# A change to a kernel

A Trainium2 kernel in raw Bass. Each change is traced through the code before it is run; then its result is given, and at the end why.

## The inputs

From the reference program:

~~~python
D_MODEL = 1024
BATCH = 1
SEQ = 256
DEPTH = 1
HEAD_DIM = 64
N_BRANCHES = 4
BRANCH_WIDTH = D_MODEL // 4
A_HEADS = BRANCH_WIDTH // HEAD_DIM
A_PATTERNS = ((128, 1), (512, 4), (2048, 16))
A_BLOCK = 128
B_HEADS = BRANCH_WIDTH // HEAD_DIM
B_LATENT = D_MODEL // 16
IDX_HEADS = 8
IDX_DIM = 32
TOPK_MAX = 256
TOPK_DIV = 4
Q_BLOCK = 128
C_HEADS = 4
C_KEY_DIM = 32
C_VAL_DIM = BRANCH_WIDTH // C_HEADS
C_GATE_RANK = 16
C_GATE_TAU = 16.0
C_CHUNK = 64
D_HEADS = 4
D_HEAD_SIZE = BRANCH_WIDTH // D_HEADS
D_DECAY_RANK = 16
D_ICLR_RANK = 16
D_GATE_RANK = 32
D_GN_EPS = 64e-5
D_IN_WIDTH = 3 * BRANCH_WIDTH + D_DECAY_RANK + D_ICLR_RANK + D_GATE_RANK
RPB_BUCKETS = 32
RPB_MAX_DIST = 2048
RPB_HEADS = A_HEADS + B_HEADS
MOE_GROUPS = 4
MOE_PER_GROUP = 8
MOE_EXPERTS = MOE_GROUPS * MOE_PER_GROUP
MOE_TOPK = 2
MOE_HIDDEN = 256
DN_ALPHA = (2 * DEPTH) ** 0.25
DN_BETA = (8 * DEPTH) ** -0.25
LN_EPS = 1e-5
IN_WIDTH = sum(w for _, w in IN_SPLITS)
DEPTH_2 = 2
GRID_W = 64
def setup_inputs(seed=0):
    out = dict(first_inputs(seed))
    for name, value in second_inputs(seed + 1).items():
        if name != "x":
            out[name + "_2"] = value
    return out
def setup_inputs(seed=0):
    import zlib
    import numpy as np
    out = dict(_drawn_inputs(seed))
    spreads = {}
    factors = {'b_kv_gain': 5.534,
     'c_a_up': 2.863,
     'c_norm_gain': 4.887,
     'd_w2': 4.626,
     'd_a0': 6.289,
     'd_k_k': 8.0,
     'd_k_a': 4.491,
     'd_gn_w': 6.473,
     'd_gn_b': 8.0,
     'ln_b': 3.063,
     'router_g_bias': 8.0,
     'router_e_bias': 7.97,
     'ctx_2': 5.646,
     'l0_q_gain_2': 8.0,
     'l0_k_gain_2': 8.0,
     'l0_rpb_2': 8.0,
     'l0_ln1_b_2': 2.796,
     'l0_conv_b_2': 8.0,
     'l0_ln2_b_2': 2.796,
     'l1_cq_gain_2': 8.0,
     'l1_ckv_gain_2': 8.0,
     'l1_w_uq_2': 5.625,
     'l1_ln1_b_2': 2.926,
     'l1_conv_b_2': 36.273,
     'l1_ln2_b_2': 2.868}
    for name, (base, spread) in spreads.items():
        noise = np.random.default_rng([zlib.crc32(name.encode()), seed]).standard_normal(out[name].shape)
        drawn = base * np.exp(spread * noise) if base else spread * noise
        out[name] = __import__('jax').numpy.asarray(drawn.astype(out[name].dtype))
    for name, factor in factors.items():
        out[name] = (out[name] * factor).astype(out[name].dtype)
    return out
~~~

## The kernel

This version passes the check below. Parts that the changes do not touch are left out, as marked.

~~~python
import math
from contextlib import ExitStack
import numpy as np
import concourse.bass as bass
# ... lines 5 to 10 stand in the diff
P = 128
D = 1024
KC = D // P
S = 256
NBANK = 8
RING = 6
SPLIT_RING = 3
BLOCKS = 8
TILE = BLOCKS * P
# ... lines 20 to 22 left out
MLA_SCALE = 96 ** -0.5
TAKEN = -3e38
# ... lines 25 to 30 stand in the diff
CH = 64
NCH = S // CH
# ... lines 33 to 44 left out
IN_BLOCKS = ["iq0", "iq1", "ik", "iw", "ckv", "bq0", "bq1", "small", "dr0", "dr1", "dk0", "dk1", "dv0", "dv1",
             "cq", "ck", "cv0", "cv1", "cg0", "cg1", "aq0", "aq1", "ak0", "ak1", "av0", "av1"]
# ... lines 47 to 53 stand in the diff
    first, at = {}, 0
    for name, n in order:
# ... lines 56 to 70 stand in the diff
        out[name] = (at, n)
        at += n
# ... lines 73 to 88 left out
def build(nc, wall, consts, params, xin, ctxin, rpb_pad, out):
    first, n_tiles, stage_tiles = stream_plan()
    split_order = [first[st] + n for st in SPLIT for n in range(stage_tiles[st])]
# ... lines 92 to 98 stand in the diff
        return t
    with ExitStack() as ctx:
        def sb(name, shape, dtype=F32):
            return ctx.enter_context(nc.sbuf_tensor(name, shape, dtype))
# ... lines 103 to 105 left out
        def sem(name):
            if name not in sems:
                sems[name] = ctx.enter_context(nc.semaphore(name))
            return sems[name]
        ring = sb("ring", [P, RING, TILE])
        w_hi = sb("w_hi", [P, SPLIT_RING, TILE], F32R)
        w_lo = sb("w_lo", [P, SPLIT_RING, TILE], F32R)
# ... lines 113 to 115 left out
        XC = sb("XC", [P, KC, 2 * S])
# ... lines 117 to 119 left out
        BIGR = as_f32r("BIG_f32r", 3 * 4096)
# ... lines 121 to 124 left out
        SV = sb("SV", [P, 96])
        arena_n = 17472
        AR = sb("AR", [P, arena_n])
        ARR = as_f32r("AR_f32r", arena_n)
        ps = [ctx.enter_context(nc.psum_tensor(f"bank{b}", [P, 512], F32))[:, :] for b in range(NBANK)]
        def c_(name):
            o, n = CONST[name]
            return con[:, o:o + n]
# ... lines 133 to 138 left out
            def take_f32r(self, *shape):
                return self.take(*shape, region=self.region_f32r)
# ... lines 141 to 153 left out
        X1 = XC[:, :, 0:S]
# ... lines 155 to 213 left out
        def ln_bufs(n):
            z = Z[:, 0:KC * n].rearrange("p (k t) -> p k t", k=KC)
# ... lines 216 to 233 stand in the diff
        kb = a2.take(4, 512)
        V0 = a2.take(4, 640)
# ... lines 236 to 263 left out
        y1_hi, y1_lo = [BIGR[:, o:o + 2048].rearrange("p (k t) -> p k t", k=KC) for o in (8192, 10240)]
# ... lines 265 to 271 stand in the diff
        w_free = sem("ring_slots_freed")
        w_high = sem("weight_high_parts")
        w_split = sem("weight_tiles_split")
        w_used = sem("split_tiles_used")
# ... lines 276 to 326 left out
        plan = []
        def add(*names):
            plan.extend(names)
# ... lines 330 to 346 left out
        plan.append("ALL_BANKS")
# ... lines 348 to 354 stand in the diff
            + [("l0in", m) for m in range(7, 13)] + [("rope0", m) for m in range(5)] \
# ... lines 356 to 359 left out
        for half, chunks in enumerate((range(UP_A), range(UP_A, FF))):
# ... lines 361 to 369 left out
        for half, chunks in enumerate((range(UP_A), range(UP_A, FF))):
# ... lines 371 to 374 left out
        job, at, uses = {}, 0, [0] * NBANK
        moe_uses = None
        turn = NBANK
        for name in plan:
# ... lines 379 to 381 left out
            if name == "ALL_BANKS":
# ... lines 383 to 388 left out
                continue
# ... lines 390 to 398 stand in the diff
            at += 1
        def bank(eng, name):
            b, use = job[name]
            eng.wait_ge(bank_ready[b], use)
            return ps[b]
        def evacuated(eng, name):
            b, use = job[name]
            eng.wait_ge(bank_free[b], use)
        def frees(ins, name):
            ins.then_inc(bank_free[job[name][0]], 1)
        def bc(ap, n):
            return ap.unsqueeze(1).broadcast_to([ap.shape[0], n, ap.shape[1]])
        block = ctx.enter_context(nc.Block())
        @block.sync
        def _(sp):
            for t in range(RING):
                if t == 1:
# ... lines 416 to 437 stand in the diff
                sp.dma_start(out[k], X1[:, k, :]).then_inc(sem("stored"), 16)
            sp.wait_ge(sem("stored"), 16 * KC)
        @block.gpsimd
        def _(gp_):
            evacuated(gp_, "t5")
            gp_.dma_start(scr_t5, rows8[0:8, :].unsqueeze(1).broadcast_to([8, 16, 512])).then_inc(sem("t5_rows"), 16)
            gp_.wait_ge(sem("t5_rows"), 16)
            for i in range(2):
                for a in range(8):
                    src = bass.AP(scr_t5.tensor, 255 - P * i - 16 * a, [[511, 16], [16 * 512, 8], [1, S]])
                    gp_.dma_start(bias1[16 * a:16 * a + 16, :, i, :], src).then_inc(sem("bias1"), 16)
# ... lines 449 to 460 stand in the diff
                        src = bass.AP(scr_na.tensor, h * CH * 896 + (3 - 2 * i - r) * P + 63,
# ... lines 462 to 474 stand in the diff
                if use > 1:
                    pe.wait_ge(bank_free[b], use - 1)
                return ps[b]
            def mm(o, lhsT, rhs, start=True, stop=True, done=None, **kw):
                ins = nc.tensor.matmul(o, lhsT, rhs, start=start, stop=stop, **kw)
                note(ins, done)
            def note(ins, done):
                if done is not None:
                    ins.then_inc(bank_ready[job[done][0]], 1)
                elif state["pending"] is not None:
                    ins.then_inc(*state["pending"])
                    state["pending"] = None
            def release():
                if state["held"]:
                    free = w_used if state["tile"] in split_at else w_free
                    more = 0
                    if state["pending"] is not None:
                        assert state["pending"][0] is free
                        more = state["pending"][1]
                    state["pending"] = (free, state["held"] + more)
                    state["held"] = 0
            def tile(stage, n):
                t = first[stage] + n
                if t != state["tile"]:
# ... lines 499 to 501 left out
                    if t in split_at:
                        pe.wait_ge(w_split, split_at[t] + 1)
                    else:
                        pe.wait_ge(w_ready[t % RING], 16 * (t // RING + 1))
# ... lines 506 to 509 left out
            def hold(stage, n0, n):
                ws = [tile(stage, n0)]
                for q in range(1, n):
                    t = first[stage] + n0 + q
                    if q < n - 1:
                        pe.wait_ge(w_ready[t % RING], 16 * (t // RING + 1))
# ... lines 516 to 518 left out
            def held_last():
                pe.wait_ge(w_ready[state["tile"] % RING], 16 * (state["tile"] // RING + 1))
# ... lines 521 to 527 left out
            def split_product(o, w, blk, x_hi, x_lo, start, stop, done=None, **kw):
                cs = slice(blk * P, (blk + 1) * P)
                split_sum(o, (w[0][:, cs], w[1][:, cs]), (x_hi, x_lo), start, stop, done, **kw)
# ... lines 531 to 538 left out
            def transpose(o, i, ident, done=None):
                note(nc.tensor.transpose(o, i, ident), done)
# ... lines 541 to 791 left out
                        w = tile("merge", m * 5 + n)
# ... lines 793 to 798 left out
                    w = tile("merge", m * 5 + 4)
# ... lines 800 to 811 left out
            pe.wait_ge(sem("ln_out"), KC)
            router = p_("router").rearrange("p (k n) -> p k n", k=KC)
            for t in range(2):
                b = open_(("rt", t))
# ... lines 816 to 871 stand in the diff
            for kind, n in L0_ORDER:
# ... lines 873 to 882 left out
                elif n == 5:
                    b = open_(("l0in", n))
                    w = tile("l0in", n)
                    for t in range(4):
                        ts = slice(t * P, (t + 1) * P)
                        for k in range(KC):
                            cs = slice(k * P, (k + 1) * P)
                            last = t == 3 and k == KC - 1
# ... lines 891 to 897 left out
                w = tile("l0in", 14 + k // 2)
# ... lines 899 to 910 left out
            for m in range(KC):
                b = open_(("l0out", m))
                split_linear(("l0out", m), "l0out", m * KC, KC, (y0_hi, y0_lo), b, None if m else (sem("y_split"), 0))
# ... lines 914 to 953 left out
                        split_product(b[:, q * S:(q + 1) * S], tile("l1uq", n // BLOCKS), n % BLOCKS, cq_hi[:, k, :],
                                      cq_lo[:, k, :], k == 0, k == 5,
                                      bank_ready[job[("uq", m)][0]] if q and k == 5 else None)
# ... lines 957 to 987 left out
        def _(act):
            seq = [0]
            chain = sem("act_seq")
            def step(ins, name=None):
                if name is None:
                    seq[0] += 1
                    ins.then_inc(chain, 1)
                    act.wait_ge(chain, seq[0])
                else:
                    counts[name] = counts.get(name, 0) + 1
                    ins.then_inc(sem(name), 1)
                    act.wait_ge(sem(name), counts[name])
            counts = {}
            def tell(ins, name):
                counts[name] = counts.get(name, 0) + 1
                ins.then_inc(sem(name), 1)
# ... lines 1004 to 1086 left out
            act.wait_ge(w_ready[3], 16)
# ... lines 1088 to 1206 left out
            act.wait_ge(sem("merged"), KC)
            tell(f(mg_hi[:, KC - 1, :], mergedT[:, KC - 1, :], ACT.Copy), "merged_high")
# ... lines 1209 to 1264 stand in the diff
                h_high(512, 0)(k)
            for n in range(18):
# ... lines 1267 to 1284 left out
                src = b.rearrange("p (a b) -> p a b", a=4) if n == 5 else b[:, :]
# ... lines 1286 to 1318 left out
                def hidden_high(j):
                    act.wait_ge(sem("ff_raw"), l * FF + j + 1)
                    tell(f(u_hi[:, j % HF, 0:n], u_raw[:, j % 2, 0:n], ACT.Copy), "ff_high")
# ... lines 1322 to 1382 left out
        def _(dve):
# ... lines 1384 to 1388 left out
            def low(i, t, r_need):
                dve.wait_ge(w_high, r_need)
                V.tensor_tensor(w_lo[:, i % SPLIT_RING, :], ring[:, t % RING, :],
                                w_hi[:, i % SPLIT_RING, :].bitcast(F32), ALU.subtract).then_inc(w_split, 1)
            def feed(stage, n):
                t = first[stage] + n
                end = split_at[min(t + SPLIT_RING, run_end(t + 1 if t >= 0 else 1)) - 1] + 1
                for i in range(fed[0], end):
                    low(i, split_order[i], i + 1)
                fed[0] = max(fed[0], end)
            def rest(o, x, high):
                return V.tensor_tensor(o, x, high.bitcast(F32), ALU.subtract)
            def step(ins, name=None):
                if name is None:
                    seq[0] += 1
                    ins.then_inc(chain, 1)
                    dve.wait_ge(chain, seq[0])
                else:
                    counts[name] = counts.get(name, 0) + 1
                    ins.then_inc(sem(name), 1)
                    dve.wait_ge(sem(name), counts[name])
            def tell(ins, name):
                counts[name] = counts.get(name, 0) + 1
                ins.then_inc(sem(name), 1)
# ... lines 1413 to 1713 left out
            for m in range(KC):
# ... lines 1715 to 1731 left out
                     "gates_used")
# ... lines 1733 to 1738 stand in the diff
                frees(V.scalar_tensor_tensor(z[:, m, :], X1[:, m, :], ALPHA1, b[:, 0:S], ALU.mult, ALU.add),
# ... lines 1740 to 1743 left out
            def first_max(t, vals, m, eq, incl, oh, w):
                step(V.tensor_scalar(eq, vals, m, None, ALU.is_equal))
# ... lines 1746 to 1762 stand in the diff
                frees(V.tensor_tensor(lg[:, t, :], b[:, 0:36], p_("router_bias"), ALU.add), ("rt", t))
# ... lines 1764 to 1766 left out
                R = [rt[:, t, n, :] for n in range(12)]
# ... lines 1768 to 1776 left out
                step(V.scalar_tensor_tensor(R[5], R[8], 4 * NEG, R[5], ALU.mult, ALU.add))
# ... lines 1778 to 1829 stand in the diff
                step(V.tensor_copy(SV[0:1, 54:55], z[0:1, m, 0:1]), "mean_in")
            feed("l0in", 0)
            layer_norm("b", S, 1e-5)
            def modulate(l, q, n, which):
# ... lines 1834 to 1836 left out
                def chunk(k):
                    if k < KC:
                        dve.wait_ge(sem("ln_out"), nth(which) + (min(2 * k + 2, KC) if which == "b" else k + 1))
# ... lines 1840 to 1943 left out
            def hidden_low(l, j, n):
                dve.wait_ge(sem("ff_high"), l * FF + j + 1)
                tell(rest(u_lo[:, j % HF, 0:n], u_raw[:, j % 2, 0:n], u_hi[:, j % HF, 0:n]), "ff_split")
# ... lines 1947 to 1978 left out
            feed("l1uq", stage_tiles["l1uq"] - 1)
# ... lines 1980 to 1994 left out
            for k in range(KC):
                dve.wait_ge(sem("ln_out"), nth("f") + k + 1)
# ... lines 1997 to 1999 left out
    def put(name, a, rows=P):
# ... lines 2001 to 2004 left out
    half = np.arange(P) // 64
# ... lines 2006 to 2011 left out
    pos = np.arange(S)
# ... lines 2013 to 2056 left out
        for half in range(2):
# ... lines 2058 to 2061 left out
def lay_out(v):
    f32 = np.float32
    def blocks(w, order="mk"):
        kk, mm = w.shape
        b = w.reshape(kk // P, P, mm // P, P)
        b = b.transpose(2, 0, 1, 3) if order == "mk" else b.transpose(0, 2, 1, 3)
        return b.reshape(-1, P, P)
    def tiles(bl):
        n = -(-len(bl) // BLOCKS)
        if len(bl) < n * BLOCKS:
            bl = np.concatenate([bl, np.zeros((n * BLOCKS - len(bl), P, P), f32)])
        return bl.reshape(n, BLOCKS, P, P).transpose(0, 2, 1, 3).reshape(n, P, TILE)
# ... lines 2074 to 2091 left out
    parts = [w1]
# ... lines 2093 to 2096 left out
    mg = np.concatenate([gt.transpose(1, 0, 2, 3, 4).reshape(KC, 32, P, P),
                         br.transpose(1, 0, 2, 3, 4).reshape(KC, 8, P, P)], 1).reshape(-1, P, P)
# ... lines 2099 to 2106 stand in the diff
    parts.append(w[:, 1792:].reshape(4, 2, P, 512).transpose(0, 2, 1, 3).reshape(4, P, TILE))
# ... lines 2108 to 2110 left out
    def ff(l):
        up = tiles(blocks(v[f"l{l}_w_up_2"]).reshape(2, FF, KC, P, P).transpose(1, 0, 2, 3, 4).reshape(-1, P, P))
        down = v[f"l{l}_w_down_2"]
# ... lines 2114 to 2123 left out
    for which in (1, 0):
        parts.append(ukv[:, :, :, which, :].reshape(2, P, TILE))
# ... lines 2126 to 2132 stand in the diff
        a = np.asarray(a, f32)
        par[r0:r0 + a.shape[0], o:o + a.shape[1]] = a
# ... lines 2135 to 2170 left out
    rows = np.zeros((34, 8), f32)
# ... lines 2172 to 2177 left out
    xt = np.ascontiguousarray(v["x"][0].T).reshape(KC, P, S)
# ... lines 2179 to 2191 left out
~~~

## The check

Each version is built for the chip and then run in the instruction-level simulator with its race detector on. The run must end, and the outputs must be finite and agree with the reference within bounds. A version can fail by a data race, a semaphore race, a deadlock, NaN or inf, wrong values, a read of memory that it has not written, or a refusal by the build. The simulator fills memory that was never written with NaN and refuses most reads of bytes that still belong to an earlier tile. The race detector takes semaphore waits and drains, with what follows from them, as order. Queue order serves between TensorE's matmuls and transposes, except in the row-tile case below; on another engine it does not order a compute instruction's write after an earlier compute instruction's read, whatever the distance. It also counts as data races, when nothing orders them, two engines on one PSUM bank and 32-partition quadrant, reads included; two matmuls from different row tiles of one tiling mode into one bank and quadrant; and two Pool instructions in which different Q7 cores both read or both write the same 16 partitions, the cores being counted from each operand's start partition. A wait on an engine's compute instruction covers its earlier compute instructions. Most reads of SBUF or PSUM bytes last written under another tensor's name are refused, padding included.

## Change 1, to the kernel above

~~~diff
--- before.py
+++ after.py
@@ -5,6 +5,7 @@
 from concourse import mybir
 F32 = mybir.dt.float32
 F32R = mybir.dt.float32r
+I32 = mybir.dt.int32
 ALU = mybir.AluOpType
 ACT = mybir.ActivationFunctionType
 AX = mybir.AxisListType
@@ -25,6 +26,10 @@
 ALPHA1 = 2.0 ** 0.25
 ALPHA2 = 4.0 ** 0.25
 EXPERTS = 32
+SLOTS = 64
+EXTRA = 2 * S // (SLOTS + 1)
+MOE_BLOCKS = EXPERTS + EXTRA
+AWAY = 1e4
 FF = 22
 HF = FF // 2
 ADA = 6 * D
@@ -47,7 +52,7 @@
 R_W, R_A, R_G, R_C = 0, 32, 64, 96
 def stream_plan():
     order = [("in", 26), ("ada0", ADA // 128), ("ada1", ADA // 128), ("merge", 40), ("out", 8)]
-    order += [("moe", 6 * EXPERTS)]
+    order += [("moe", 6 * MOE_BLOCKS)]
     order += [("l0in", 18), ("l0out", 8), ("l0upA", 24), ("l0downA", HF), ("l0upB", 20), ("l0downB", HF)]
     order += [("l1in", 9), ("l1uq", 12), ("l1ukv", 4), ("l1out", 8), ("l1upA", 24), ("l1downA", HF), ("l1upB", 20),
               ("l1downB", HF)]
@@ -56,15 +61,15 @@
         first[name] = at
         at += n
     return first, at, dict(order)
-SPLIT = ("in", "merge", "out", "moe", "l0in", "l0out", "l0upA", "l0downA", "l0upB", "l0downB", "l1in", "l1uq", "l1out", "l1upA", "l1downA", "l1upB", "l1downB")
+SPLIT = ("in", "merge", "out", "l0in", "l0out", "l0upA", "l0downA", "l0upB", "l0downB", "l1in", "l1uq", "l1out", "l1upA", "l1downA", "l1upB", "l1downB")
 UP_A = HF + 1
-def moe_tiles():
-    tiles = []
-    for e in range(EXPERTS):
-        tiles += [("gate", e), ("up", e)]
-        if e:
-            tiles.append(("down", e - 1))
-    return tiles + [("down", EXPERTS - 1)]
+def moe_stream():
+    items = []
+    for b in range(MOE_BLOCKS):
+        items += [(b, q) for q in range(4)]
+        if b:
+            items += [(b - 1, 4), (b - 1, 5)]
+    return items + [(MOE_BLOCKS - 1, 4), (MOE_BLOCKS - 1, 5)]
 def columns(items):
     at, out = 0, {}
     for name, n in items:
@@ -92,7 +97,7 @@
     split_at = {t: i for i, t in enumerate(split_order)}
     whole_at = {t: i for i, t in enumerate(t for t in range(n_tiles) if t not in split_at)}
     moe0 = first["moe"]
-    split0 = split_at[moe0]
+    moe1 = moe0 + stage_tiles["moe"]
     def run_end(t):
         while t < n_tiles and (t in split_at) == ((t - 1) in split_at or t == 0):
             t += 1
@@ -216,18 +221,35 @@
             sq = SQ[:, 0:KC * n].rearrange("p (k t) -> p k t", k=KC)
             return z, sq
         aM = Arena(AR, arena_n, 0, ARR)
-        gate_bc = aM.take(EXPERTS, S)
-        m_sg = aM.take(2, 2, S)
-        m_t = aM.take(2, 2, S)
-        mh_hi = aM.take_f32r(2, 2, S)
-        mh_lo = aM.take_f32r(2, 2, S)
+        iota = aM.take(512)
+        ones_row = aM.take(512)
+        later = aM.take(P)
         lg = aM.take(2, 36)
         rt = aM.take(2, 12, 32)
-        gateT = aM.take(S)
+        r_pos = aM.take(2, 2, 32)
+        r_cnt = aM.take(6, 32)
+        r_two = aM.take(4, 2)
+        r_ov = aM.take(3, EXTRA, 32)
+        r_few = aM.take(8, EXTRA)
+        slot_of = aM.take(2, EXTRA)
+        slot_gate = aM.take(2, EXTRA)
+        f_starts = aM.take(MOE_BLOCKS)
+        i_starts = aM.take(MOE_BLOCKS).bitcast(I32)
+        i_experts = aM.take(EXTRA).bitcast(I32)
+        sel = aM.take_f32r(2, 512)
+        Xs = aM.take(KC, 2 * S + SLOTS)
+        Xb = aM.take(2, KC, SLOTS)
+        m_h = aM.take(S)
+        m_sg = aM.take(2, SLOTS)
+        m_hT = aM.take(2, 2, SLOTS)
+        m_y = aM.take(512)
+        m_sel = aM.take(2, 2, 2 * SLOTS)
+        m_selT = aM.take(3, S)
+        assert aM.at <= arena_n - 4160
+        xt_hi = BIGR[:, 8192:10240].rearrange("p (t d) -> p t d", t=2)
+        xt_lo = BIGR[:, 10240:12288].rearrange("p (t d) -> p t d", t=2)
         def in_split(n):
             return [BIGR[:, o:o + KC * n].rearrange("p (k t) -> p k t", k=KC) for o in (8192, 4096)]
-        mx_hi = BIGR[:, 8192:10240].rearrange("p (k t) -> p k t", k=KC)
-        mx_lo = BIGR[:, 10240:12288].rearrange("p (k t) -> p k t", k=KC)
         a2 = Arena(AR, arena_n, 0, ARR)
         Q0 = a2.take(5, 512)
         qb = a2.take(4, 512)
@@ -265,7 +287,6 @@
         tq1 = SQ[:, 3072:4096].rearrange("p (a b) -> p a b", a=2)
         scr_t5 = nc.dram_tensor("t5_rows", [8, 16, 512], F32, kind="Internal").ap()
         scr_na = nc.dram_tensor("na_rows", [8, CH, 896], F32, kind="Internal").ap()
-        scr_gate = nc.dram_tensor("gate_rows", [EXPERTS, S], F32, kind="Internal").ap()
         bank_ready = [sem(f"bank_ready{b}") for b in range(NBANK)]
         bank_free = [sem(f"bank_free{b}") for b in range(NBANK)]
         w_ready = [sem(f"weights_in_slot{s}") for s in range(RING)]
@@ -348,7 +369,8 @@
         for m in range(KC):
             add(("gt", m, 0), ("gt", m, 1), ("br", m, 0), ("br", m, 1))
         add(*[("out1", m) for m in range(KC)], ("mean", "a"), ("var", "a"))
-        add(("rt", 0), ("rt", 1), "BANK4", "gateT")
+        add(("rt", 0), ("rt", 1), *[("xt", t, half) for t in range(2) for half in range(2)], "pos",
+            *[("gx", k) for k in range(KC)])
         plan.append("MOE")
         add(("mean", "b"), ("var", "b"))
         L0_ORDER = [("l0in", m) for m in range(7)] + [("qms", m) for m in range(5)] \
@@ -390,9 +412,6 @@
             if name == "MOE":
                 moe_uses = list(uses)
                 continue
-            if name == "BANK4":
-                at += -(at - 4) % NBANK
-                continue
             b = at % turn
             uses[b] += 1
             job[name] = (b, uses[b])
@@ -416,22 +435,41 @@
                     sp.wait_ge(sem("x_in"), 16)
                 sp.dma_start(ring[:, t, :], wall[t]).then_inc(w_ready[t], 16)
             t = RING
+            pad = stage_tiles["moe"] - 6 * EXPERTS
+            stream = moe_stream()
+            expert = {}
             while t < n_tiles:
                 old = t - RING
                 place = split_at if old in split_at else whole_at
                 freed = w_split if old in split_at else w_free
                 end = min(run_end(old + 1) + RING, n_tiles)
-                rounds = (end - t) // RING
+                for edge in (moe0, moe1):
+                    if t < edge:
+                        end = min(end, edge)
+                in_moe = moe0 <= t < moe1
+                back = pad if t >= moe1 else 0
+                rounds = 0 if in_moe else (end - t) // RING
                 if rounds > 1:
                     with sp.Fori(0, rounds) as r:
                         for q in range(RING):
                             sp.wait_ge(freed, r * RING + (place[old] + q + 1))
-                            sp.dma_start(ring[:, (t + q) % RING, :], wall[r * RING + (t + q)])\
+                            sp.dma_start(ring[:, (t + q) % RING, :], wall[r * RING + (t - back + q)])\
                                 .then_inc(w_ready[(t + q) % RING], 16)
                     t += rounds * RING
                 while t < end:
+                    src = wall[t - back]
+                    if in_moe:
+                        b, q = stream[t - moe0]
+                        if b < EXPERTS:
+                            src = wall[moe0 + 6 * b + q]
+                        else:
+                            n = b - EXPERTS
+                            if n not in expert:
+                                sp.wait_ge(sem("moe_table"), 1)
+                                expert[n] = sp.value_load(i_experts[0:1, n:n + 1], min_val=0, max_val=EXPERTS - 1)
+                            src = wall[expert[n] * 6 + (moe0 + q)]
                     sp.wait_ge(freed, place[t - RING] + 1)
-                    sp.dma_start(ring[:, t % RING, :], wall[t]).then_inc(w_ready[t % RING], 16)
+                    sp.dma_start(ring[:, t % RING, :], src).then_inc(w_ready[t % RING], 16)
                     t += 1
             for k in range(KC):
                 sp.wait_ge(sem("result_chunks"), k + 1)
@@ -449,12 +487,7 @@
             gp_.dma_start(scr_na, bass.AP(rpb_pad.tensor, 0, [[896, 8], [0, CH], [1, 896]])).then_inc(sem("na_rows"), 16)
             gp_.wait_ge(sem("merged"), KC)
             gp_.dma_start(XC[:, :, S:2 * S], ctxin.rearrange("k p t -> p k t")).then_inc(sem("ctx_in"), 16)
-            gp_.wait_ge(sem("gateT_ready"), 1)
-            gp_.dma_start(scr_gate, gateT[0:EXPERTS, :]).then_inc(sem("gate_rows"), 16)
-            gp_.wait_ge(sem("gate_rows"), 16)
-            gp_.dma_start(gate_bc, bass.AP(scr_gate.tensor, 0, [[0, P], [S, EXPERTS], [1, S]])).then_inc(sem("gate_bc"), 16)
             gp_.wait_ge(sem("na_rows"), 16)
-            gp_.wait_ge(sem("moe_hidden"), EXPERTS)
             for h in range(8):
                 for i in range(2):
                     for r in range(2):
@@ -462,13 +495,21 @@
                                       [[895, CH], [P, 4], [1, CH]])
                         dst = na_bias[64 * r:64 * r + 64, h, i, :].rearrange("p (a b) -> p a b", a=4)
                         gp_.dma_start(dst, src).then_inc(sem("na_bias"), 16)
+            gp_.wait_ge(sem("moe_table"), 1)
+            for k in range(KC):
+                evacuated(gp_, ("gx", k))
+            for b in range(MOE_BLOCKS):
+                at = gp_.value_load(i_starts[0:1, b:b + 1], min_val=0, max_val=2 * S)
+                if b >= 2:
+                    gp_.wait_ge(sem("moe_gu"), b - 1)
+                nc.gpsimd.tensor_copy(Xb[:, b % 2, :, :], Xs[:, :, bass.ds(at, SLOTS)]).then_inc(sem("moe_x"), 1)
         @block.tensor
         def _(pe):
             state = {"tile": None, "held": 1, "pending": None, "at": 0}
             def open_(name):
                 b, use = job[name]
                 if b < ADA_BANK or name != "mods" and name[0] != "ada":
-                    while plan[state["at"]] in ("MOE", "BANK4", "ADA_BANKS", "ALL_BANKS"):
+                    while plan[state["at"]] in ("MOE", "ADA_BANKS", "ALL_BANKS"):
                         state["at"] += 1
                     assert plan[state["at"]] == name, (plan[state["at"]], name)
                     state["at"] += 1
@@ -816,56 +857,86 @@
                 for k in range(KC):
                     mm(b[:, 0:36], X1[:, k, t * P:(t + 1) * P], router[:, k, :], k == 0, k == KC - 1,
                        ("rt", t) if k == KC - 1 else None)
-            release()
-            pe.wait_ge(sem("x_split"), KC)
-            def split_tile(n, r=None, last=False):
-                i = split0 + n
-                pe.wait_ge(w_split, i + 1 if r is None else r * 12 + (i + 1))
-                state["pending"] = (w_used, 1)
-                return w_hi[:, i % SPLIT_RING, :], w_lo[:, i % SPLIT_RING, :]
-            def hidden(e_par, base, r=None):
-                for part in range(2):
-                    b = ps[2 * e_par + part]
-                    for m in range(2):
-                        n = base + 2 * part + m
-                        w = split_tile(n, r)
-                        if n == 0:
-                            state["pending"] = None
-                        for k in range(KC):
-                            split_product(b[:, m * S:(m + 1) * S], w, k, mx_hi[:, k, :], mx_lo[:, k, :],
-                                          k == 0, k == KC - 1,
-                                          sem("moe_gate" if part == 0 else "moe_up") if m == 1 and k == KC - 1 else None)
-            def down(e_par, base, r=None, last=False):
+            for t in range(2):
+                for half in range(2):
+                    b = open_(("xt", t, half))
+                    for c in range(4):
+                        transpose(b[:, c * P:(c + 1) * P], X1[:, 4 * half + c, t * P:(t + 1) * P], ident,
+                                  ("xt", t, half) if c == 3 else None)
+            picked = lambda t: rt[:, t, 1, :]
+            b = open_("pos")
+            pe.wait_ge(sem("rt_picked"), 2)
+            mm(b[:, 0:32], later, picked(0))
+            mm(b[:, 32:64], later, picked(1), True, False)
+            mm(b[:, 32:64], c_("ones"), picked(0), False, True)
+            mm(b[:, 64:96], c_("ones"), picked(0), True, False)
+            mm(b[:, 64:96], c_("ones"), picked(1), False, True, "pos")
+            for t in range(2):
+                for half in range(2):
+                    evacuated(pe, ("xt", t, half))
+            pe.wait_ge(sem("sel_ready"), 2)
+            for k in range(KC):
+                b = open_(("gx", k))
+                for n, (t, part) in enumerate((t, part) for t in range(2) for part in (xt_hi, xt_lo)):
+                    mm(b, part[:, t, k * P:(k + 1) * P], sel[:, t, :], n == 0, n == 3, ("gx", k) if n == 3 else None)
+            def moe_up(n):
+                pe.wait_ge(sem("moe_x"), n + 1)
+                for k in range(KC):
+                    w = tile("moe", tile_at[n, k // 2])
+                    for half in range(2):
+                        c0 = (k % 2) * 512 + half * S
+                        ins = nc.tensor.matmul(ps[0][64 * half:64 * half + 64, 0:S], Xb[:, n % 2, k, :], w[:, c0:c0 + S],
+                                               start=k == 0, stop=k == KC - 1, tile_position=(0, 64 * half))
+                        if k == KC - 1 and half:
+                            ins.then_inc(sem("moe_gu"), 1)
+                        else:
+                            note(ins, None)
+            def moe_down(n):
+                pe.wait_ge(sem("moe_hid"), n + 1)
                 for k in range(2):
-                    w = split_tile(base + k, r)
-                    for m in range(KC):
-                        split_product(ps[4 + m // 2][:, (m % 2) * S:(m % 2 + 1) * S], w, m, mh_hi[:, e_par, k, :],
-                                      mh_lo[:, e_par, k, :], False, last and k == 1 and m % 2 == 1,
-                                      sem("moe_down") if k == 1 and m == KC - 1 else None, skip_group_check=True)
-            assert job["gateT"][0] >= 4 and len({job[("rt", t)][0] for t in range(2)} & {0, 1}) == 0
-            for bb in range(2):
-                pe.wait_ge(bank_free[bb], moe_uses[bb])
-            hidden(0, 0)
-            b = open_("gateT")
-            for t in range(2):
-                pe.wait_ge(sem("gate_ready"), t + 1)
-                transpose(b[0:EXPERTS, t * P:(t + 1) * P], rt[:, t, 11, :], ident, "gateT" if t else None)
-            for bb in range(2, NBANK):
+                    w = tile("moe", tile_at[n, 4 + k])
+                    for half in range(2):
+                        ins = nc.tensor.matmul(ps[2][64 * half:64 * half + 64, :], m_hT[:, n % 2, k, :],
+                                               w[:, half * 512:half * 512 + 512], start=k == 0, stop=k == 1,
+                                               tile_position=(0, 64 * half))
+                        if k and half:
+                            ins.then_inc(sem("moe_y"), 1)
+                        else:
+                            note(ins, None)
+            def moe_scatter(n):
+                pe.wait_ge(sem("moe_selT"), n + 1)
+                pe.wait_ge(sem("moe_y_out"), n + 1)
+                for c in range(4):
+                    for half in range(2):
+                        m = 4 * half + c
+                        r = slice(64 * half, 64 * half + 64)
+                        ins = nc.tensor.matmul(ps[4 + m // 2][:, (m % 2) * S:(m % 2 + 1) * S], m_y[r, c * P:(c + 1) * P],
+                                               m_selT[r, n % 3, :], start=False,
+                                               stop=n == MOE_BLOCKS - 1 and m % 2 == 1,
+                                               skip_group_check=True, tile_position=(64 * half, 0))
+                        if c == 3 and half:
+                            ins.then_inc(sem("moe_out"), 1)
+            tile_at = {item: i for i, item in enumerate(moe_stream())}
+            for bb in range(NBANK):
                 pe.wait_ge(bank_free[bb], moe_uses[bb])
             for bb in range(4):
                 mm(ps[4 + bb][:, :], c_("zeros"), con[:, 0:512], True, False, skip_group_check=True)
-            with pe.Fori(0, (EXPERTS - 2) // 2) as r:
-                for s in range(2):
-                    hidden((1 + s) % 2, 4 + 6 * s, r)
-                    pe.wait_ge(sem("moe_hidden"), r * 2 + (s + 1))
-                    down(s % 2, 8 + 6 * s, r)
-            end = 4 + 6 * (EXPERTS - 2)
-            hidden(1, end)
-            pe.wait_ge(sem("moe_hidden"), EXPERTS - 1)
-            down(0, end + 4)
-            pe.wait_ge(sem("moe_hidden"), EXPERTS)
-            down(1, end + 6, last=True)
-            state["tile"], state["held"] = first["moe"] + stage_tiles["moe"] - 1, 1
+            for n in range(MOE_BLOCKS + 2):
+                if n < MOE_BLOCKS:
+                    moe_up(n)
+                if n >= 2:
+                    moe_scatter(n - 2)
+                if n < MOE_BLOCKS:
+                    pe.wait_ge(sem("moe_h"), n + 1)
+                    for c in range(2):
+                        ins = nc.tensor.transpose(ps[1][:, c * P:(c + 1) * P], m_h[:, c * P:(c + 1) * P], ident)
+                    ins.then_inc(sem("moe_tr"), 1)
+                    pe.wait_ge(sem("moe_sel"), n + 1)
+                    for t in range(2):
+                        ins = nc.tensor.transpose(ps[3][:, t * P:(t + 1) * P], m_sel[:, n % 2, t, :], ident)
+                    ins.then_inc(sem("moe_st"), 1)
+                if 1 <= n <= MOE_BLOCKS:
+                    moe_down(n - 1)
             pe.wait_ge(sem("z_written"), KC)
             norm_sums("b", S)
             x = in_split(512)
@@ -1209,56 +1280,24 @@
             for m in range(KC):
                 feed("out", m)
             layer_norm("a", S, "ln1g", "ln1b", lambda k: X1[:, k, :])
-            feed("moe", 0)
-            for k in range(KC):
-                act.wait_ge(sem("ln_out"), k + 1)
-                tell(f(mx_hi[:, k, :], X1[:, k, :], ACT.Copy), "x_high")
-            def highs(c, n, r=None):
-                for i in range(c, c + n):
-                    need = 16 * ((moe0 + i) // RING + 1)
-                    act.wait_ge(w_ready[(moe0 + i) % RING], need if r is None else r * (16 * 12 // RING) + need)
-                    q = split0 + i
-                    if q >= SPLIT_RING:
-                        act.wait_ge(w_used, q - SPLIT_RING + 1 if r is None else r * 12 + (q - SPLIT_RING + 1))
-                    f(w_hi[:, q % SPLIT_RING, :], ring[:, (moe0 + i) % RING, :], ACT.Copy).then_inc(w_high, 1)
             for t in range(2):
-                if t:
-                    highs(3, 1)
+                for half in range(2):
+                    tell(f(xt_hi[:, t, half * 512:(half + 1) * 512], bank(act, ("xt", t, half)), ACT.Copy), "xt_high")
                 act.wait_ge(sem("rt_neg"), t + 1)
                 tell(f(rt[:, t, 0, 0:4], lg[:, t, 0:4], ACT.Exp, bias=SV[:, 16 + t:17 + t],
                        accum_out=SV[:, 20 + t:21 + t]), "rt_gexp")
                 act.wait_ge(sem("rt_diff"), t + 1)
                 tell(f(SV[:, 32 + t:33 + t], SV[:, 28 + t:29 + t], ACT.Exp), "rt_eexp")
-            frees(f(gateT[0:EXPERTS, :], bank(act, "gateT")[0:EXPERTS, 0:S], ACT.Copy), "gateT")
-            evacuated(act, "gateT")
-            tell(f(SV[0:1, 40:41], gateT[0:1, 0:1], ACT.Copy), "gateT_ready")
-            def silu(par_, n):
-                act.wait_ge(sem("moe_gate"), n + 1)
-                f(m_sg[:, par_, :, :], ps[2 * par_].rearrange("p (a b) -> p a b", a=2), ACT.Silu)\
+            for k in range(0, KC, 2):
+                frees(f(Xs[:, k, 0:512], bank(act, ("gx", k)), ACT.Copy), ("gx", k))
+            for n in range(MOE_BLOCKS):
+                act.wait_ge(sem("moe_gu"), n + 1)
+                f(m_h, ps[0][:, 0:S], ACT.Copy).then_inc(sem("moe_h"), 1)
+                act.wait_ge(sem("moe_tr"), n + 1)
+                f(m_sg, ps[1][:, 0:S].rearrange("p (c q s) -> p c q s", c=2, q=2)[:, :, 0, :], ACT.Silu)\
                     .then_inc(sem("moe_silu"), 1)
-            def hidden_high(par_, n):
-                act.wait_ge(sem("moe_raw"), n + 1)
-                if not isinstance(n, int) or n >= 2:
-                    act.wait_ge(sem("moe_down"), n - 1)
-                f(mh_hi[:, par_, :, :], m_t[:, par_, :, :], ACT.Copy).then_inc(sem("moe_high"), 1)
-            def expert(par_, n, c, r=None, last=False):
-                hidden_high(1 - par_, n - 1)
-                if c > 4:
-                    highs(c + 2, 2, r)
-                silu(par_, n)
-                highs(c + 4, 2 if last else 4, r)
-            silu(0, 0)
-            highs(4, 4)
-            for e in (1, 2):
-                expert(e % 2, e, 6 * e - 2)
-            with act.Fori(0, (EXPERTS - 4) // 2) as r:
-                for s in range(2):
-                    expert((1 + s) % 2, r * 2 + (3 + s), 16 + 6 * s, r)
-            e = EXPERTS - 1
-            expert(1, e, 6 * e - 2, last=True)
-            hidden_high(1, e)
-            highs(6 * EXPERTS - 2, 2)
-            fed[0] = split0 + 6 * EXPERTS
+                act.wait_ge(sem("moe_st"), n + 1)
+                f(m_selT[:, n % 3, :], ps[3][:, 0:S], ACT.Copy).then_inc(sem("moe_selT"), 1)
             feed("l0in", 0)
             layer_norm("b", S, "ln2g", "ln2b", lambda k: X1[:, k, :])
             for k in range(KC):
@@ -1733,6 +1772,13 @@
                 step(V.tensor_tensor(mergedT[:, m, :], tmpm[:, m % 2, 0, 0, :], tmpm[:, m % 2, 0, 1, :], ALU.add),
                      "merged")
             merged_low(KC - 1)
+            step(V.memset(iota, 1.0))
+            step(V.memset(ones_row, 1.0))
+            step(V.tensor_tensor_scan(iota, ones_row, ones_row, 0.0, ALU.mult, ALU.add))
+            step(V.tensor_tensor(later, c_("ident"), iota[:, 0:P], ALU.mult))
+            step(V.tensor_reduce(r_two[:, 2, 0:1], later, AX.X, ALU.add))
+            step(V.tensor_scalar(later, iota[:, 0:P], r_two[:, 2, 0:1], None, ALU.is_gt))
+            step(V.memset(Xs[:, :, 2 * S:], 0.0))
             for m in range(KC):
                 feed("out", m)
                 b = bank(dve, ("out1", m))
@@ -1746,17 +1792,7 @@
                 step(V.tensor_tensor_scan(incl, c_("scan_ones")[:, 0:w], eq, 0.0, ALU.mult, ALU.max))
                 step(V.tensor_copy(oh[:, 0:1], incl[:, 0:1]))
                 step(V.tensor_tensor(oh[:, 1:w], incl[:, 1:w], incl[:, 0:w - 1], ALU.subtract))
-            feed("moe", 0)
-            for k in range(KC):
-                dve.wait_ge(sem("x_high"), k + 1)
-                tell(rest(mx_lo[:, k, :], X1[:, k, :], mx_hi[:, k, :]), "x_split")
-            def lows(c, n, r=None):
-                for i in range(c, c + n):
-                    q = split0 + i
-                    low(q, moe0 + i, q + 1 if r is None else r * 12 + (q + 1))
             for t in range(2):
-                if t:
-                    lows(3, 1)
                 def sv(n):
                     return SV[:, n + t:n + t + 1]
                 b = bank(dve, ("rt", t))
@@ -1778,52 +1814,98 @@
                 step(V.tensor_reduce(sv(24), R[5], AX.X, ALU.max))
                 first_max(t, R[5], sv(24), R[6], R[7], R[9], 32)
                 step(V.tensor_tensor(sv(28), sv(24), sv(22), ALU.subtract), "rt_diff")
+                step(V.tensor_tensor(rt[:, t, 1, :], R[8], R[9], ALU.add), "rt_picked")
+                for half in range(2):
+                    n = 2 * t + half
+                    hs = slice(half * 512, (half + 1) * 512)
+                    dve.wait_ge(sem("xt_high"), n + 1)
+                    frees(rest(xt_lo[:, t, hs], bank(dve, ("xt", t, half)), xt_hi[:, t, hs]), ("xt", t, half))
+            def over(ap, n):
+                return ap.unsqueeze(2).broadcast_to([P, ap.shape[1], n])
+            cnt, upto, start = r_cnt[:, 0, :], r_cnt[:, 1, :], r_cnt[:, 2, :]
+            more, more_upto = r_cnt[:, 3, :], r_cnt[:, 4, :]
+            b = bank(dve, "pos")
+            pos = b[:, 0:64].rearrange("p (t e) -> p t e", t=2)
+            step(V.tensor_copy(cnt, b[:, 64:96]))
+            step(V.tensor_tensor_scan(upto, c_("scan_ones")[:, 0:32], cnt, 0.0, ALU.mult, ALU.add))
+            step(V.scalar_tensor_tensor(start, upto, 1.0, cnt, ALU.add, ALU.subtract))
+            step(V.tensor_tensor(r_pos[:, 0, :, :], pos, bc(start, 2), ALU.add))
+            for q, hot in enumerate((8, 9)):
+                step(V.tensor_tensor(r_pos[:, 1, :, :], r_pos[:, 0, :, :], rt[:, :, hot, :], ALU.mult))
+                step(V.tensor_reduce(r_two[:, q, :], r_pos[:, 1, :, :], AX.X, ALU.add))
+            for t in range(2):
+                step(V.tensor_scalar(sel[:, t, :], iota, r_two[:, 0, t:t + 1], None, ALU.is_equal))
+                step(V.scalar_tensor_tensor(sel[:, t, :], iota, r_two[:, 1, t:t + 1], sel[:, t, :].bitcast(F32),
+                                            ALU.is_equal, ALU.add), "sel_ready")
+            at_slot = r_pos[:, 0, :, :]
+            frees(V.scalar_tensor_tensor(r_pos[:, 1, :, :], pos, AWAY + 1.0, rt[:, :, 1, :], ALU.add, ALU.mult), "pos")
+            evacuated(dve, "pos")
+            step(V.tensor_scalar(at_slot, r_pos[:, 1, :, :], AWAY, None, ALU.subtract))
+            step(V.tensor_scalar(more, cnt, float(SLOTS), None, ALU.is_gt))
+            for n in range(2, S // SLOTS):
+                step(V.scalar_tensor_tensor(more, cnt, float(n * SLOTS), more, ALU.is_gt, ALU.add))
+            step(V.tensor_tensor_scan(more_upto, c_("scan_ones")[:, 0:32], more, 0.0, ALU.mult, ALU.add))
+            past, hot, prod = r_ov[:, 0, :, :], r_ov[:, 1, :, :], r_ov[:, 2, :, :]
+            nth_ = iota[:, 0:EXTRA]
+            whose, skipped, first_slot, round_, begin = [r_few[:, n, :] for n in range(5)]
+            step(V.tensor_tensor(past, bc(more_upto, EXTRA), over(nth_, 32), ALU.is_lt))
+            step(V.tensor_reduce(whose, past, AX.X, ALU.add))
+            step(V.tensor_tensor(prod, past, bc(more, EXTRA), ALU.mult))
+            step(V.tensor_reduce(skipped, prod, AX.X, ALU.add))
+            step(V.tensor_tensor(prod, past, bc(cnt, EXTRA), ALU.mult))
+            step(V.tensor_reduce(first_slot, prod, AX.X, ALU.add))
+            step(V.tensor_tensor(round_, nth_, skipped, ALU.subtract))
+            step(V.scalar_tensor_tensor(begin, round_, float(SLOTS), first_slot, ALU.mult, ALU.add))
+            step(V.tensor_scalar(f_starts[:, EXPERTS:], begin, 2.0 * S, None, ALU.min))
+            step(V.tensor_scalar(f_starts[:, 0:EXPERTS], start, 1.0, None, ALU.subtract))
+            step(V.tensor_copy(i_starts, f_starts))
+            step(V.tensor_scalar(r_few[:, 5, :], whose, EXPERTS - 1.0, None, ALU.min))
+            step(V.tensor_copy(i_experts, r_few[:, 5, :]), "moe_table")
+            for k in range(1, KC, 2):
+                frees(V.tensor_copy(Xs[:, k, 0:512], bank(dve, ("gx", k))), ("gx", k))
+            for t in range(2):
+                def sv(n):
+                    return SV[:, n + t:n + t + 1]
+                R = [rt[:, t, n, :] for n in range(12)]
                 dve.wait_ge(sem("rt_gexp"), t + 1)
                 dve.wait_ge(sem("rt_eexp"), t + 1)
                 step(V.tensor_scalar(sv(34), sv(32), 1.0, sv(20), ALU.add, ALU.mult))
                 step(V.reciprocal(sv(36), sv(34)))
                 step(V.scalar_tensor_tensor(R[10], R[9], sv(32), R[8], ALU.mult, ALU.add))
-                step(V.tensor_scalar(R[11], R[10], sv(36), None, ALU.mult), "gate_ready")
-            def gated_hidden(par_, n):
-                dve.wait_ge(sem("moe_silu"), n + 1)
-                V.tensor_tensor(m_t[:, par_, :, :], m_sg[:, par_, :, :], gate_of(n), ALU.mult)\
-                    .then_inc(sem("moe_gated"), 1)
-            def raw_hidden(par_, n):
-                dve.wait_ge(sem("moe_gated"), n + 1)
-                dve.wait_ge(sem("moe_up"), n + 1)
-                V.tensor_tensor(m_t[:, par_, :, :], m_t[:, par_, :, :],
-                                ps[2 * par_ + 1].rearrange("p (a b) -> p a b", a=2), ALU.mult)\
-                    .then_inc(sem("moe_raw"), 1)
-            def hidden_low(par_, n):
-                dve.wait_ge(sem("moe_high"), n + 1)
-                rest(mh_lo[:, par_, :, :], m_t[:, par_, :, :], mh_hi[:, par_, :, :]).then_inc(sem("moe_hidden"), 1)
-            def gate_of(e):
-                rows = gate_bc[:, e:e + 1, :] if isinstance(e, int) else gate_bc[:, bass.ds(e, 1), :]
-                return rows.broadcast_to([P, 2, S])
-            def expert(par_, n, c, r=None, last=False):
-                hidden_low(1 - par_, n - 1)
-                if c > 4:
-                    lows(c + 2, 2, r)
-                gated_hidden(par_, n)
-                lows(c + 4, 2, r)
-                raw_hidden(par_, n)
-                if not last:
-                    lows(c + 6, 2, r)
-            lows(4, 4)
-            dve.wait_ge(sem("gate_bc"), 16)
-            gated_hidden(0, 0)
-            raw_hidden(0, 0)
-            for e in (1, 2):
-                expert(e % 2, e, 6 * e - 2)
-            with dve.Fori(0, (EXPERTS - 4) // 2) as r:
-                for s in range(2):
-                    expert((1 + s) % 2, r * 2 + (3 + s), 16 + 6 * s, r)
-            e = EXPERTS - 1
-            expert(1, e, 6 * e - 2, last=True)
-            hidden_low(1, e)
-            lows(6 * EXPERTS - 2, 2)
-            fed[0] = split0 + 6 * EXPERTS
-            dve.wait_ge(sem("moe_down"), EXPERTS)
+                step(V.tensor_scalar(R[11], R[10], sv(36), None, ALU.mult))
+            def selection(n):
+                if n >= 2:
+                    dve.wait_ge(sem("moe_st"), n - 1)
+                for t in range(2):
+                    if n < EXPERTS:
+                        where, gate = at_slot[:, t, n:n + 1], rt[:, t, 11, n:n + 1]
+                    else:
+                        where, gate = slot_of[:, t, n - EXPERTS:n - EXPERTS + 1], slot_gate[:, t, n - EXPERTS:n - EXPERTS + 1]
+                    ins = V.tensor_scalar(m_sel[:, n % 2, t, :].rearrange("p (a b) -> p a b", a=2),
+                                          bc(iota[:, 0:SLOTS], 2), where, gate, ALU.is_equal, ALU.mult)
+                ins.then_inc(sem("moe_sel"), 1)
+            selection(0)
+            selection(1)
+            step(V.tensor_scalar(r_few[:, 6, :], whose, 1.0, None, ALU.add))
+            step(V.tensor_tensor(hot, bc(iota[:, 0:32], EXTRA), over(r_few[:, 6, :], 32), ALU.is_equal))
+            for t in range(2):
+                step(V.tensor_tensor(prod, hot, bc(at_slot[:, t, :], EXTRA), ALU.mult))
+                step(V.tensor_reduce(slot_of[:, t, :], prod, AX.X, ALU.add))
+                step(V.scalar_tensor_tensor(slot_of[:, t, :], round_, -float(SLOTS), slot_of[:, t, :], ALU.mult, ALU.add))
+                step(V.tensor_tensor(prod, hot, bc(rt[:, t, 11, :], EXTRA), ALU.mult))
+                step(V.tensor_reduce(slot_gate[:, t, :], prod, AX.X, ALU.add))
+            for n in range(MOE_BLOCKS + 1):
+                if n < MOE_BLOCKS:
+                    dve.wait_ge(sem("moe_silu"), n + 1)
+                    V.tensor_tensor(m_hT[:, n % 2, :, :], m_sg,
+                                    ps[1][:, 0:S].rearrange("p (c q s) -> p c q s", c=2, q=2)[:, :, 1, :], ALU.mult)\
+                        .then_inc(sem("moe_hid"), 1)
+                if n:
+                    dve.wait_ge(sem("moe_y"), n)
+                    V.tensor_copy(m_y, ps[2]).then_inc(sem("moe_y_out"), 1)
+                if n + 2 < MOE_BLOCKS:
+                    selection(n + 2)
+            dve.wait_ge(sem("moe_out"), MOE_BLOCKS)
             for m in range(KC):
                 step(V.scalar_tensor_tensor(z[:, m, :], X1[:, m, :], ALPHA1, ps[4 + m // 2][:, (m % 2) * S:(m % 2 + 1) * S],
                                             ALU.mult, ALU.add), "z_written")
@@ -2099,8 +2181,9 @@
     parts.append(tiles(mg))
     parts.append(tiles(blocks(v["w_out"][0])))
     moe = {"gate": v["moe_w_gate"][0], "up": v["moe_w_up"][0], "down": v["moe_w_down"][0]}
-    parts.append(np.concatenate([tiles(blocks(moe[kind][e], "km" if kind == "down" else "mk"))
-                                 for kind, e in moe_tiles()]))
+    gu = np.stack([moe["gate"].reshape(EXPERTS, 4, 2, P, 256), moe["up"].reshape(EXPERTS, 4, 2, P, 256)], 4)
+    gu = gu.transpose(0, 1, 3, 2, 4, 5).reshape(EXPERTS, 4, P, TILE)
+    parts.append(np.concatenate([gu, moe["down"].reshape(EXPERTS, 2, P, TILE)], 1).reshape(-1, P, TILE))
     w = v["l0_w_in_2"]
     qa = w[:, 0:512].reshape(D, 2, 4, 64).transpose(0, 2, 1, 3).reshape(D, 512)
     parts.append(tiles(blocks(np.concatenate([qa, w[:, 512:1792]], 1))))
@@ -2126,7 +2209,7 @@
     parts.append(tiles(blocks(v["l1_w_out_2"])))
     parts += ff(1)
     wall = np.concatenate(parts)
-    assert wall.shape[0] == stream_plan()[1], (wall.shape, stream_plan()[1], [x.shape[0] for x in parts])
+    assert wall.shape[0] == stream_plan()[1] - 6 * EXTRA, (wall.shape, stream_plan()[1], [x.shape[0] for x in parts])
     par = np.zeros((P, NPARAM), f32)
     def put(name, a, r0=0):
         o, n = PARAM[name]
~~~

### Trace

1. Hunks in order.
 - Constants: SLOTS 64, EXTRA 512//65 = 7, MOE_BLOCKS 39, I32.
 - Plan: the moe stage has 234 ring tiles, leaves SPLIT, and is ordered by `moe_stream`.
 - Arena `aM`: new iota, later, r_*, sel, Xs, Xb, m_h, m_sg, m_hT, m_y, m_sel, m_selT; xt_hi/xt_lo in BIGR.
 - Bank plan: xt, pos and gx replace BANK4 and gateT.
 - SP: ring refill with `value_load` of i_experts.
 - Pool: gate DMAs and the `moe_hidden` wait leave; the Xs to Xb copies enter.
 - PE: xt, pos, gx, then moe_up, moe_down, moe_scatter and transposes on banks 0 to 7.
 - ACT: xt_high, even gx, m_h, silu, selT.
 - DVE: constants, slot tables, sel, odd gx, selection, m_hT, m_y.
 - Host: expert tiles relaid; wall is 6*EXTRA tiles shorter.

2. Space. The `aM` takes run 512+512+128+72+768 = 1992; +128+192+8+672+56+14+14+39+39+7 = 3161; sel 1024 gives 4185; Xs 8*576 gives 8793; Xb 1024 gives 9817; m_h to m_selT add 256+128+256+512+512+768 and end at 12249. The assert allows 17472-4160 = 13312, so it holds. The arena itself does not grow.

3. Early writes. `V.memset(iota, 1.0)` now runs before the out stage, and the na_bias DMAs lose the `moe_hidden` wait. Do older arena readers still live there? The placement of mergedT, mg_hi and na_bias is in left-out lines; the assert with 4160 words of tail suggests that na_bias (4096 words) is kept clear of `aM`. Nothing printed shows a clash, and this stays open.

4. Router part. The PE opens rt, xt, pos, gx in plan order. xt_lo (DVE) waits `xt_high`; the PE waits on the freeing of all four xt banks before gx and on `sel_ready` 2. The pos matmuls wait `rt_picked` 2. gx 7 lands eight turns after pos, in its bank, and pos is freed by DVE before its first wait on an odd gx. No cycle appears.

5. Slot arithmetic. `later[p, j]` is 1 for j > p, so pos counts earlier tokens. `start` is 1-based and iota starts at 1, so sel matches. `at_slot` is pos+1 where picked and -1e4 elsewhere. For overflow, `round_` is at least 1 and `begin` is clamped to 512; Xs has 576 columns, so a 64-wide read stays inside. `Xs[:, :, 2 * S:]` is memset by DVE before its odd-gx frees, which Pool waits on. The reads are written and in bounds.

6. Tile positions. moe_up and moe_down use (0, 64*half) into different quadrants of one bank: column tiles of one row tile, which the Trainium skill's PSUM page permits. moe_scatter uses row tiles (0,0) and (64,0): m = 4*half + c sends half 0 to banks 4 and 5, half 1 to banks 6 and 7. No bank receives both row tiles. The zero matmuls with start=True set the bits for banks 4 to 7, so start=False adds.

7. Reuse, middle trip n = 10. moe_up(10) writes ps[0] after the PE waited `moe_h` 10, so ACT's read of block 9 is done. m_y: DVE's copy of block 10 waits `moe_y` 11, after scatter(9) in PE order. m_sel: selection(10) waits `moe_st` 9, which covers block 8. m_selT has three slots: block 10 waits `moe_st` 11, posted after scatter(8), while slot 1 was last read by scatter(7). Xb: copy 10 waits `moe_gu` 9, which covers block 8. ps[2]: moe_down(10) follows scatter(9), which waited `moe_y_out` 10. These close.

8. ps[1] and m_sg have one copy each. ACT's silu and DVE's `V.tensor_tensor(m_hT[:, n % 2, :, :], m_sg, ps[1]...` read block n from ps[1]. What holds the PE transposes of block n+1 until DVE has read?
 - Before those transposes the PE waits `moe_h` n+2, which covers ACT's silu of block n but not DVE.
 - `moe_hid` n+1 is waited only in moe_down(n), at the end of PE trip n+1, after the transposes.
 - Another DVE wait is in `moe_scatter(n - 2)`. In PE trip 11 that is scatter(9), needing `moe_y_out` 10. DVE posts that in its trip 10, after m_hT of block 10, so the wait covers the read. The middle trip is ordered, and so is the last one, by the same line.

9. First trip of the same pair. PE trip 0: moe_up(0), `moe_h` 1, transposes into ps[1], `moe_sel` 1, transposes into ps[3]. PE trip 1: moe_up(1), then `if n >= 2` skips the scatter, then `moe_h` 2, then transposes into ps[1]. Could any of these waits carry DVE's read of block 0?
 - `moe_x` 2 comes from Pool copy 1, which has no `moe_gu` wait; its earlier waits reach DVE only up to the table and gx.
 - `moe_h` 2 comes from ACT after `moe_gu` 2, and earlier `moe_tr` 1 and `moe_st` 1. `moe_st` 1 rests on `moe_sel` 1, which is selection(0), issued before DVE's loop.
 - The weight tiles rest on SP and on `w_free`, posted by the PE.
 - `moe_sel` 2 comes after the ps[1] transposes and is selection(1), again before DVE's loop.
 So no printed wait puts m_hT of block 0 before the second write of ps[1]. DVE still has the slot_of and slot_gate steps between selection(1) and that read, so it may be late.

10. The same gap on SBUF: ACT's silu of block 1 writes m_sg after `moe_gu` 2 and `moe_tr` 2, neither covering DVE's read of m_sg for block 0. From block 2 on, `moe_tr` follows scatter(0), which waited `moe_y_out` 1. Only the first handover is uncovered.

11. Other places. SP's `end` is cut at both moe edges and `src` uses `t - back` afterwards; 234-192 = 42 = pad agrees with the host's 6*EXTRA. moe_up's k//2 tile and (k%2)*512 columns match the gate/up relayout. The final DVE wait `moe_out` 39 covers the last scatter. No fault there.

12. Weighing. Values are likely right in time, since moe_up(1) is sixteen matmuls long, but the detector takes waits and drains, not time, as order. The first fault met is the write of ps[1] by block 1's transposes against DVE's unordered read of block 0 in the same bank and quadrants, with m_sg next. Left-out `tile` lines are the only place where another wait could stand. The forecast is a data race.

Verdict before the run: it fails with a data race (chance of passing: 12 in 100).

### Result

The version failed with a data race.

~~~text
PsumBankConflict: PSUM bank conflict (core 0): PE WRITE(bank1) and the earlier DVE READ(bank1) both use PSUM bank 1, partitions 0-31, and nothing orders them: the earlier instruction is DVE instruction #576 and engine PE is only synchronized with DVE instructions through #561.
Prior Instruction I-17942 : DVE TensorTensor wait:S[moe_silu]>=1 out=[dt.float32@AR_set+10201:[[17472, 128], [1, 128]]] in=[dt.float32@AR_set+10073:[[17472, 128], [1, 128]], dt.float32@bank1_set+64:[[512, 128], [128, 2], [1, 64]]] op=AluOpType.mult  update:S[moe_hid]++1
Current Instruction I-5449 :  PE Matmult wait:S[moe_h]>=2 out=[dt.float32@bank1_set:[[512, 128], [1, 128]]] in=[dt.float32@con_set:[[3588, 128], [1, 128]], dt.float32@AR_set+9817:[[17472, 128], [1, 128]]] start_tensor_calc=True stop_tensor_calc=True is_transpose=True tile_size=(128, 128) tile_position=(0, 0) 
~~~

## Trying a fix

Steps 9 and 10 found it: PE's matmult waiting `moe_h` 2 is block 1's transpose into bank 1, and DVE #576, waiting `moe_silu` 1, is block 0's read. A repair owes PE a `moe_hid` wait; placed there, it also orders `m_sg` through `moe_tr`.

~~~diff
--- before.py
+++ after.py
@@ -928,4 +928,6 @@
                     moe_scatter(n - 2)
                 if n < MOE_BLOCKS:
+                    if n:
+                        pe.wait_ge(sem("moe_hid"), n)
                     pe.wait_ge(sem("moe_h"), n + 1)
                     for c in range(2):
~~~

Before block n's transposes the PE now waits for DVE's product of block n - 1, so bank 1 and, through `moe_tr`, `m_sg` are ordered. No cycle arises: that product needs only `moe_silu` n, fed by the previous PE trip. The other handovers close by their printed waits. What remains is a fault hidden behind this one, in the later blocks, the left-out placement of `na_bias`, or the values. Chance of passing: 85 in 100.

The patched version passed the check.

The run confirms that the wait orders bank 1, and `m_sg` through `moe_tr`; on a chip it was not run. The patch cures the fault. It adds an order only in trip 1; later trips had the order already. "needs only `moe_silu` n" is false: in DVE's queue the product also follows `moe_y` n - 2 and `moe_st` n - 1, both from earlier PE trips. A `moe_hid` wait ahead of ACT's `m_h` copy would serve too.

## Why change 1 failed

By the check's text, two engines on one PSUM bank and quadrant need an order. Before the change two bank pairs alternated, and the `moe_hidden` wait ahead of each `down` came before a pair's reuse, the first reuse included. The Trainium skill's PSUM page makes an actual overlap a hardware error with mostly wrong reads, so on a chip the result can be wrong when DVE's read is late enough to meet or follow that write (inferred, not run).

The trace in hindsight. The forecast before the first run was right, and steps 8 to 10 decided it. The limit #561 bears out step 9: from DVE's read #576 back over twelve steps and the two instructions of `selection(1)` lies the last one of `selection(0)`. Recounted: the arena sum 12249 (`m_h` at 9817, `m_sg` at 10073 and `m_hT` at 10201 match), the 42 padding tiles, and the waits of trips 10 and 11. Step 1's "wall is 6*EXTRA tiles shorter" holds only against the stream: `wall` has 192 expert tiles before and after the change. Step 9's account of the weight tiles is false for the first six of `moe`: SP waits there on `w_split`, which DVE posts for tiles of `out`, but that is before the routing, so it does not cover DVE's read of block 0 either. Step 3 guessed at the placement of `na_bias` and stayed open; the patched version's pass settles it for the checker only. Step 12's doubt about the left-out `tile` lines is settled by the message.

To carry over. When a software-pipelined loop reuses a buffer, in PSUM or in SBUF, check the first trips separately: a wait inside a stage that starts at `n >= 2` cannot protect a handover from block 0 to block 1 that takes place in trip 1.
